# A change to a kernel

A Trainium2 kernel in raw Bass. Each change is traced through the code before it is run; then its result is given, and at the end why.

## The inputs

From the reference program:

~~~python
D_MODEL = 1024
BATCH = 1
SEQ = 1024
DEPTH = 2
GRID_W = 64
CTX_LEN = 256
HEAD_DIM = 64
ROPE_THETA = 10000.0
EPS = 1e-6
Q_BLOCK = 128
NEG_INF = -1e30
ATTN_SCALE = HEAD_DIM ** -0.5
A_HEADS = 8
A_KV_HEADS = 2
B_HEADS = 8
B_KV_HEADS = 2
B_WINDOW = 128
C_WIDTH = 512
C_CONV = 31
D_HEADS = 8
NA_KH = 8
NA_KW = 16
A_Q = A_HEADS * HEAD_DIM
A_KV = A_KV_HEADS * HEAD_DIM
B_Q = B_HEADS * HEAD_DIM
B_KV = B_KV_HEADS * HEAD_DIM
D_W = D_HEADS * HEAD_DIM
EVEN_WIDTHS = (A_Q, A_KV, A_KV, A_Q, B_Q, B_KV, B_KV, B_Q)
ODD_WIDTHS = (C_WIDTH, C_WIDTH, C_WIDTH, D_W, D_W, D_W, D_W)
EVEN_IN = sum(EVEN_WIDTHS)
ODD_IN = sum(ODD_WIDTHS)
EVEN_MIX = A_Q + B_Q
ODD_MIX = C_WIDTH + D_W
DEPTH_2 = 1
CHUNK = 64
N_MIXERS = 4
GLA_HEADS = 4
GLA_DK = (D_MODEL // 2) // GLA_HEADS
GLA_DV = D_MODEL // GLA_HEADS
GLA_GATE_RANK = 16
GLA_TAU = 16.0
GLA_IN = 2 * GLA_HEADS * GLA_DK + 2 * GLA_HEADS * GLA_DV + GLA_GATE_RANK
POOL_WINDOWS = (2, 4, 8, 16)
POOL_GROUPS = len(POOL_WINDOWS)
def setup_inputs(seed=0):
    out = dict(first_inputs(seed))
    for name, value in second_inputs(seed + 1).items():
        if name != "x":
            out[name + "_2"] = value
    return out
def setup_inputs(seed=0):
    import zlib
    import numpy as np
    out = dict(_drawn_inputs(seed))
    spreads = {}
    factors = {'mod_b': 3.976,
     'norm_g': 5.072,
     'a_q_gain': 8.0,
     'a_k_gain': 8.0,
     'b_sink': 8.0,
     'c_dw_b': 8.0,
     'c_ln_g': 7.54,
     'c_ln_b': 8.0,
     'd_rpb': 8.0,
     'ffn_norm_w_2': 4.266,
     'final_norm_w_2': 2.838,
     'gla_norm_w_2': 4.95,
     'ffn_conv_b_2': 4.321}
    for name, (base, spread) in spreads.items():
        noise = np.random.default_rng([zlib.crc32(name.encode()), seed]).standard_normal(out[name].shape)
        drawn = base * np.exp(spread * noise) if base else spread * noise
        out[name] = __import__('jax').numpy.asarray(drawn.astype(out[name].dtype))
    for name, factor in factors.items():
        out[name] = (out[name] * factor).astype(out[name].dtype)
    return out
~~~

## The kernel

This version passes the check below. Parts that the changes do not touch are left out, as marked.

~~~python
from contextlib import ExitStack
import concourse.bass as bass
from concourse import mybir
from concourse.alu_op_type import AluOpType as ALU
ACT = mybir.ActivationFunctionType
F32 = mybir.dt.float32
AX_X = mybir.AxisListType.X
P = 128
LAT, CTX, D = 1024, 256, 1024
TOK = LAT + CTX
KT = D // P
BANK = 512
SLOT = 3 * BANK
HEADS, DH, QT = 8, 64, LAT // P
EPS = 1e-6
WSLOTS = 4
UP_T, DOWN_K = 44, 22
GH, GDV, CHUNK, NCH = 4, 256, 64, LAT // 64
CONV = 31
PAD = CONV // 2
GRID = 64
# ... lines 22 to 28 stand in the diff
    GBASE[_n] = NW
    NW += _c
VEC = [("c", 16), ("mod_b", 48), ("norm_g", 16), ("q_gain", 1), ("k_gain", 1), ("sink", 8), ("conv_w", 4 * CONV),
       ("conv_b", 4), ("ln_g", 4), ("ln_b", 4), ("final_g", 8), ("mix_g", 8), ("ffn_g", 8), ("out_g", 8),
# ... lines 33 to 40 left out
def product_tiles():
    out = [("mod0", "mod", 0), ("n0", "nrm", 0)]
    for ph in ("evA", "evB"):
        for m in range(5):
            out.append((ph, "qk", m))
            if ph == "evA" and m >= 1:
                out.append((ph, "ssq", m - 1))
        out += [(ph, "v", i) for i in range(TOK // P)]
        if ph == "evA":
            out.append((ph, "ssq", 4))
        out += [(ph, "gate", m) for m in range(4)]
    out += [("evO", "res", m) for m in range(KT)]
    out += [("n1", "nrm", 0)]
    for j in range(4):
        out += [("od", "cgl", j), ("od", "cv", j)]
    out += [("od", "v", i) for i in range(TOK // P)]
    out += [("od", "cg", j) for j in range(4)]
    out += [("od", "dq", j) for j in range(4)]
    out += [("od", "dk", j) for j in range(4)]
    out += [("od", "dg", j) for j in range(4)]
    out += [("od", "lnm", 0), ("od", "lnv", 0)]
    out += [("odO", "res", m) for m in range(KT)]
# ... lines 63 to 69 left out
    out += [("glaO", "res", m) for m in range(KT)]
    out += [("n4", "nrm", 0)]
    out += [("up", "up", m) for m in range(UP_T)]
    out += [("down", "res", m) for m in range(KT)]
    out += [("n5", "nrm", 0)]
# ... lines 75 to 87 stand in the diff
            for i, j in enumerate(range(0, nt, 4)):
                st["T"].append((tg, u, j, min(4, nt - j), "act" if i else "dve"))
                tg += 1
        v = s - 4
        if 0 <= v < n and v % heads_per_group == heads_per_group - 1:
# ... lines 93 to 104 stand in the diff
        def sb(name, shape):
            return ctx.enter_context(nc.sbuf_tensor(name, shape, F32))
        def sem(name):
            return ctx.enter_context(nc.semaphore(name))
        XL = sb("x_lat", [P, KT, LAT])
        XC = sb("x_ctx", [P, KT * CTX])
# ... lines 111 to 114 left out
        SC = sb("silu_c", [P, KT, 2])
        MOD = sb("modulation", [P, 2, 24, 2])
# ... lines 117 to 120 left out
        NSINK = sb("negated_sink", [P, HEADS])
        MODRAW = sb("modulation_raw", [P, 24, 2])
        ARENA = 41760
        A = sb("arena", [P, ARENA])
        expanded = nc.dram_tensor("expanded_bias", (HEADS, RPB_ROWS, GRID, GRID), F32, kind="Internal").ap()
        ps = ctx.enter_context(nc.psum_tensor("ps", [P, 8 * BANK], F32))
        def area(off, *shape):
            n = 1
            for x in shape:
                n *= x
            assert off + n <= ARENA, (off, n)
            v = A[:, off:off + n]
            if len(shape) == 2:
                v = v.rearrange("p (a b) -> p a b", a=shape[0])
            return v
        def vcol(name, i=0, n=1):
            return V[:, VOFF[name] + i:VOFF[name] + i + n]
        W = area(0, WSLOTS, KT * P).rearrange("p s (k m) -> p s k m", k=KT)
        H = area(4096, KT, TOK)
        QK = area(14336, 5, TOK)
        VE = area(20736, TOK // P, P)
        G = area(22016, KT, TOK)
        ROPE = area(32256, 2, LAT)
        SCR = 34304
        SQ = area(SCR, 2, TOK)
        RS = area(SCR + 2 * TOK, TOK)
        SW = area(SCR + 3 * TOK, LAT)
        U = area(14336, 4, LAT + 2 * PAD)
        CG = area(18552, 4, LAT)
        DQ = area(22648, 4, LAT)
        DK = area(26744, 4, TOK)
        DV = area(31864, TOK // P, 512)
        DG = area(36984, 4, LAT)
        BT = area(4096, 2, HEADS * D_LOCAL)
        HG = area(4096, KT, LAT)
        GQT = area(12288, 4, LAT)
        GKT = area(16384, 4, LAT)
        GV = area(20480, QT, D)
        GR = area(28672, KT, LAT)
        GLR = area(36864, LAT)
        SMASK = area(37888, LAT)
        S01 = area(38912, 2, LAT)
        STATE = area(40960, 2, GDV)
        ACTV = area(12288, DOWN_K, LAT)
        FACC = area(34816, 4, LAT)
        WD = [area(38912, DOWN_K, P), area(0, DOWN_K, P)]
        SG = area(36984, LAT)
        ZERO = area(41080, CTX)
# ... lines 169 to 171 left out
        def NSQ(ph, k):
            return {"n0": SQ, "n1": SQ, "n2": area(14336, 2, LAT), "n3": area(14336, 2, LAT),
                    "n4": area(12288, 2, LAT), "n5": area(4096, 2, LAT)}[ph][:, k % 2, :]
        def NRS(ph):
            return {"n0": RS, "n1": RS, "n2": area(18552, LAT), "n3": area(18552, LAT), "n4": area(14336, LAT),
                    "n5": area(6144, LAT)}[ph]
        def up_ffn(m):
            return m // 2 + (m % 2) * DOWN_K
        w_in = [sem(f"weights_in_slot{i}") for i in range(WSLOTS)]
        w_mod = sem("mod_weights_used")
        ps_ready = sem("product_ready")
        ps_free = [sem(f"product_slot{i}_free") for i in range(2)]
        dve_done = sem("dve_step")
        act_done = sem("act_step")
        pool_done = sem("pool_step")
# ... lines 187 to 190 left out
        bmask_in = sem("band_mask_in")
        dmask_in = [sem(f"grid_mask_in{i}") for i in range(2)]
        bias_in = [sem(f"bias_rows_in{i}") for i in range(2)]
        bias_ready = sem("bias_ready")
# ... lines 195 to 200 stand in the diff
        ms_ready = sem("mean_square_ready")
        sd_ready = sem("root_ready")
        hn = sem("normed_ready")
        h_ready = sem("h_ready")
        qk_done = sem("qk_ready")
# ... lines 206 to 236 left out
        def tile(ph, kind, i=0):
            t = TINDEX[(ph, kind, i)]
            return t, slot(t)
        NORM_CTX = ("n0", "n1")
# ... lines 241 to 248 left out
        sq_order = [("n0", 8), ("evA", 5), ("n1", 8), ("ln", 4), ("n2", 8), ("n3", 8), ("glaN", 8), ("n4", 8), ("n5", 8)]
# ... lines 250 to 252 left out
            b += n
        ms_order = [("n0", 1), ("evA", 5), ("n1", 1), ("ln", 1), ("n2", 1), ("n3", 1), ("glaN", 4), ("n4", 1), ("n5", 1)]
        MS_BASE, b = {}, 0
        for name, n in ms_order:
# ... lines 257 to 273 stand in the diff
            u["nt"] = len(u["v"])
            u["gate"] = (qcol, qcol + P)
            return u
        BM = area(SCR + 4 * 640 + BANK, 1152)
# ... lines 278 to 289 stand in the diff
                u["mask"] = BM[:, 640:1152] if qt == QT - 1 else BM[:, (128 if qt == 0 else 0):640]
            return u
        def unit_d(qt, h):
            hp = 64 * (h % 2)
            b0 = D_BASE[qt] * GRID
            u = {"h": h, "q": DQ[hp:hp + 64, h // 2, qt * P:(qt + 1) * P]}
            kk = DK[hp:hp + 64, h // 2, :]
            u["chunks"] = [(0, DK[hp:hp + 64, h // 2, b0:b0 + 512], 512),
                           (512, DK[hp:hp + 64, h // 2, b0 + 512:b0 + 640], 128),
                           (640, DK[hp:hp + 64, h // 2, LAT:TOK], CTX)]
            u["span"] = (0, D_LOCAL + CTX)
# ... lines 301 to 305 left out
        att_units = {
            "A": [unit_a(q, h, False) for q in range(QT) for h in range(HEADS)]
            + [unit_a(q, h, True) for q in range(2) for h in range(HEADS)],
            "B": [unit_b(q, h, False) for q in range(QT) for h in range(HEADS)]
            + [unit_b(q, h, True) for q in range(2) for h in range(HEADS)],
            "D": [unit_d(q, h) for q in range(QT) for h in range(HEADS)],
        }
        att = {}
# ... lines 314 to 320 stand in the diff
                          (lambda a, b: G[:, 4:8, a:b]) if name == "B" else
                          (lambda a, b: DG[:, :, a:b]),
                  "sink": name == "B"}
            at["tb"] = [6 * BANK] if name == "A" else [6 * BANK, 2 * BANK]
            at["t_free"] = [sem(f"att{name}_t_free{i}") for i in range(len(at["tb"]))]
            for s in ("scores", "maxed", "exped", "t_ready", "pv", "normed", "sink_in", "sink_out", "mixed"):
                at[s] = sem(f"att{name}_{s}")
            att[name] = at
        TB, OB = 6 * BANK, 7 * BANK
        def tbank(at, tg):
            return at["tb"][tg % len(at["tb"])]
        def tfree(at, tg):
            nb = len(at["tb"])
            return at["t_free"][tg % nb], tg // nb + 1
        def tgs(at, u):
            return [x for st in at["plan"] for x in st["T"] if x[1] == u]
        def weights_done(g):
            ph = next(n for n, c in STREAM if GBASE[n] <= g < GBASE[n] + c)
# ... lines 339 to 347 stand in the diff
                key = ((ph, "cgl" if i % 2 == 0 else "cv", i // 2) if i < 8 else (ph, "v", TOK // P - 1) if i < 12 else
                       (ph, ("cg", "dq", "dk", "dg")[(i - 12) // 4], i % 4))
            elif ph == "gla":
                key = ((ph, "k", i) if i < 4 else (ph, "v", QT - 1) if i < 8 else (ph, "v", 2 * QT - 1) if i < 12 else
# ... lines 352 to 354 left out
            else:
                key = (ph, "res", i)
            return ps_ready, TINDEX[key] + 1
        block = ctx.enter_context(nc.Block())
        @block.sync
        def _(sp):
            for dst, src in ((V[:, :], vec), (CST[:, :], consts)):
                sp.dma_start(dst, src).then_inc(loads, 16)
            def load_weight(g):
                if g >= WSLOTS:
                    s, v = weights_done(g - WSLOTS)
                    sp.wait_ge(s, v)
                sp.dma_start(A[:, (g % WSLOTS) * 1024:(g % WSLOTS + 1) * 1024], wall[g]).then_inc(w_in[g % WSLOTS], 16)
            for g in range(WSLOTS):
# ... lines 369 to 372 left out
            for g in range(WSLOTS, NW):
                if g == GBASE["evO"]:
                    sp.wait_ge(qk_done, 10)
                    sp.dma_start(BM, bmask).then_inc(bmask_in, 16)
                load_weight(g)
            for m in range(KT):
                if m == 0:
                    sp.wait_ge(gm_ready, 8)
                    sp.wait_ge(ps_ready, TINDEX[("glaO", "res", 0)] + 1)
                if m == 1:
                    sp.wait_ge(ps_ready, TINDEX[("up", "up", UP_T - 1)] + 1)
                if m >= 2:
                    sp.wait_ge(ps_ready, TINDEX[("down", "res", m - 2)] + 1)
                sp.dma_start(WD[m % 2], wdown[m].rearrange("p (k m) -> p k m", k=DOWN_K)).then_inc(down_in[m % 2], 16)
            for k in range(KT):
                sp.wait_ge(h_ready, H_READY_OUT + k + 1)
                sp.dma_start(out[:, k, :], XL[:, k, :]).then_inc(outs, 16)
            sp.wait_ge(outs, 16 * KT)
        @block.gpsimd
# ... lines 392 to 397 stand in the diff
            def bias(cls):
                s = cls % 2
                qt = D_CLASS.index(cls)
                if cls == 0:
                    pool.wait_ge(table_in, 16)
                    pool.wait_ge(ps_ready, TINDEX[("od", "dg", 3)] + 1)
                    pool.wait_ge(mix_ready, 4)
                if cls >= 2:
                    last = max(i for i in range(QT) if D_CLASS[i] == cls - 2)
                    pool.wait_ge(att["D"]["maxed"], (last + 1) * HEADS)
                for half in range(2):
                    e = D_BASE[qt] - 2 * qt - half + 7 + 2
                    for h in range(HEADS):
# ... lines 411 to 416 left out
                for h in range(HEADS):
                    dst = BT[:, s, h * D_LOCAL:(h + 1) * D_LOCAL]
                    pool.tensor_tensor(dst, dst, XC[:, s * D_LOCAL:(s + 1) * D_LOCAL], ALU.add).then_inc(bias_ready, 1)
            for cls in range(5):
# ... lines 421 to 427 stand in the diff
            pool.dma_start(GSMALL_2, wgate2).then_inc(small_in, 16)
        @block.tensor
        def _(pe):
# ... lines 431 to 433 left out
            def wait_weight(g):
                pe.wait_ge(w_in[g % WSLOTS], 16 * (g // WSLOTS + 1))
            def product(key, g, rhs, chunks, k_ready=None):
                t, o = tile(*key)
                wait_weight(g)
                wait_slot(t)
                for k in range(KT):
                    if k_ready:
                        pe.wait_ge(*k_ready(k))
                    for c, n in chunks:
                        mm = pe.matmul(ps[:, o + c:o + c + n], W[:, g % WSLOTS, k, :], rhs(k, c, n),
                                       start=(k == 0), stop=(k == KT - 1))
                mm.then_inc(ps_ready, 1)
            full = ((0, 512), (512, 512), (LAT, CTX))
# ... lines 448 to 450 left out
            def norm_sums(ph):
                t, o = tile(ph, "nrm")
                wait_slot(t)
                for k in range(KT):
                    pe.wait_ge(sq_ready, SQ_BASE[ph] + k + 1)
                    for c, n in (full if ph in NORM_CTX else lat):
# ... lines 457 to 459 left out
                mm.then_inc(ps_ready, 1)
            def group_sums(ph, i, mat, parts, chunks, o, sqs):
                for j in range(parts):
                    for c, n in chunks:
# ... lines 464 to 467 left out
            t, o = tile("mod0", "mod")
            for m in range(24):
                wait_weight(m)
                for k in range(KT):
                    mm = pe.matmul(ps[:, o + 2 * m:o + 2 * m + 2], W[:, m % WSLOTS, k, :], SC[:, k, :],
# ... lines 473 to 475 left out
            pe.nop().then_inc(ps_ready, 1)
            norm_sums("n0")
            def even_half(ph, first):
                g0 = GBASE[ph]
                def ssq(m):
                    t, o = tile(ph, "ssq", m)
                    wait_slot(t)
                    pe.wait_ge(sq_ready, SQ_BASE["evA"] + m + 1)
                    for c, n in full:
                        mm = pe.matmul(ps[:, o + c:o + c + n], BONES, SQ[:, m % 2, c:c + n], start=True, stop=True)
                    mm.then_inc(ps_ready, 1)
                for m in range(5):
                    product((ph, "qk", m), g0 + m, hrow, full, (lambda k: (h_ready, k + 1)) if first and m == 0 else None)
# ... lines 489 to 491 left out
                for i in range(TOK // P):
                    t, o = tile(ph, "v", i)
                    wait_slot(t)
                    for k in range(KT):
                        mm = pe.matmul(ps[:, o:o + P], H[:, k, i * P:(i + 1) * P], W[:, (g0 + 5) % WSLOTS, k, :],
                                       start=(k == 0), stop=(k == KT - 1))
                    mm.then_inc(ps_ready, 1)
                if first:
                    ssq(4)
                for m in range(4):
                    product((ph, "gate", m), g0 + 6 + m, hrow, full)
            def attention(name, t_next):
                at = att[name]
                units = at["units"]
                for s in range(2):
                    pe.wait_ge(ps_free[s], (t_next + 1 - s) // 2)
                for st in at["plan"]:
                    def scores(i):
                        u = units[st["S"]]
                        c, k, n = u["chunks"][i]
                        o = (st["S"] % 2) * SLOT
                        if i == 0 and st["S"] >= 2:
                            pe.wait_ge(at["exped"], st["S"] - 1)
                        mm = pe.matmul(ps[:, o + c:o + c + n], u["q"], k, start=True, stop=True)
                        if i == len(u["chunks"]) - 1:
                            mm.then_inc(at["scores"], 1)
                    def wait_bank(tg):
                        if tg >= len(at["tb"]):
                            pe.wait_ge(*tfree(at, tg - len(at["tb"])))
                        return tbank(at, tg)
                    def transposes(i):
                        tg, u, j, n, _ = st["T"][i]
                        if i == 0:
                            pe.wait_ge(at["exped"], u + 1)
                        tb = wait_bank(tg)
                        for x in range(n):
                            mm = pe.transpose(ps[:, tb + x * P:tb + (x + 1) * P],
                                              at["P"][:, u % 2, (j + x) * P:(j + x + 1) * P], IDENT)
                        mm.then_inc(at["t_ready"], 1)
                    def values(j0, j1):
                        v = st["PV"]
                        u = units[v]
                        if j0 == 0:
                            for x in tgs(at, v):
                                pe.wait_ge(*tfree(at, x[0]))
                            if v % HEADS == 0 and v:
                                pe.wait_ge(at["normed"], v // HEADS)
# ... lines 539 to 543 left out
                    ns = len(units[st["S"]]["chunks"]) if st["S"] is not None else 0
                    nt = units[st["PV"]]["nt"] if st["PV"] is not None else 0
                    for i in range(max(ns, 2)):
                        if i < ns:
                            scores(i)
                        if i < min(len(st["T"]), 2):
# ... lines 550 to 552 left out
                    if len(st["T"]) > 2:
                        transposes(2)
                    if st["OT"]:
                        tg, g = st["OT"]
                        pe.wait_ge(at["normed"], g + 1)
                        tb = wait_bank(tg)
# ... lines 559 to 589 stand in the diff
                for x, kind in enumerate(("cgl", "cv")):
                    first = j == 0 and x == 0
                    product(("od", kind, j), g0 + 2 * j + x, hrow, lat, (lambda k: (h_ready, 8 + k + 1)) if first else None)
            for i in range(4):
                wait_weight(g0 + 8 + i)
            for i in range(TOK // P):
                t, o = tile("od", "v", i)
                wait_slot(t)
                for k in range(KT):
                    mm = pe.matmul(ps[:, o:o + 512], H[:, k, i * P:(i + 1) * P], W[:, :, k, :],
                                   start=(k == 0), stop=(k == KT - 1))
                mm.then_inc(ps_ready, 1)
            for x, kind in enumerate(("cg", "dq", "dk", "dg")):
                for j in range(4):
                    product(("od", kind, j), g0 + 12 + 4 * x + j, hrow, full if kind == "dk" else lat)
            t, o = tile("od", "lnm")
# ... lines 606 to 610 left out
            mm.then_inc(ps_ready, 1)
            t, o = tile("od", "lnv")
# ... lines 613 to 619 left out
            mm.then_inc(ps_ready, 1)
            pe.wait_ge(g_ready, G_BASE["od_end"])
            attention("D", TINDEX[("odO", "res", 0)])
            pe.wait_ge(att["D"]["mixed"], QT)
            pe.wait_ge(mix_ready, 4)
            for m in range(KT):
                product(("odO", "res", m), GBASE["odO"] + m,
# ... lines 627 to 631 left out
            g0 = GBASE["gla"]
            for m in range(4):
                product(("gla", "k", m), g0 + m, hg, lat, (lambda k: (h_ready, 24 + k + 1)) if m == 0 else None)
# ... lines 635 to 640 left out
            mm.then_inc(ps_ready, 1)
            pe.wait_ge(glr_ready, 1)
            for m in range(4):
# ... lines 644 to 647 left out
                mm.then_inc(ps_ready, 1)
# ... lines 649 to 651 left out
                for n in range(4 * m, 4 * m + 4):
# ... lines 653 to 655 left out
                    for k in range(KT):
                        mm = pe.matmul(ps[:, o:o + 512], HG[:, k, i * P:(i + 1) * P], W[:, :, k, :],
                                       start=(k == 0), stop=(k == KT - 1))
                    mm.then_inc(ps_ready, 1)
            for m in range(4):
                product(("gla", "q", m), g0 + 12 + m, hg, lat)
            for m in range(8):
                product(("gla", "r", m), g0 + 16 + m, hg, lat)
# ... lines 664 to 675 left out
            steps = GH * NCH
# ... lines 677 to 700 left out
            for h in range(GH):
# ... lines 702 to 709 left out
                mm.then_inc(ps_ready, 1)
# ... lines 711 to 716 left out
            for m in range(KT):
# ... lines 718 to 726 left out
                mm.then_inc(ps_ready, 1)
            norm_sums("n5")
        @block.scalar
        def _(act):
            count = [0]
            def link(ins):
                count[0] += 1
                ins.then_inc(act_done, 1)
                act.wait_ge(act_done, count[0])
            def ready(ph, kind, i=0):
                t, o = tile(ph, kind, i)
                act.wait_ge(ps_ready, t + 1)
# ... lines 739 to 762 left out
            act.activation(SC[:, :, :], vcol("c", 0, 16).rearrange("p (k a) -> p k a", a=2), ACT.Silu).then_inc(silu_c, 1)
# ... lines 764 to 767 left out
            def even_half(ph, first):
                for m in range(5):
                    t, o = ready(ph, "qk", m)
                    if first:
                        if m >= 2:
                            act.wait_ge(ps_ready, TINDEX[(ph, "ssq", m - 2)] + 1)
                        act.activation(QK[:, m, :], ps[:, o:o + TOK], ACT.Copy)
                        act.activation(SQ[:, m % 2, :], ps[:, o:o + TOK], ACT.Square).then_inc(sq_ready, 1)
                        act.wait_ge(sq_ready, SQ_BASE["evA"] + m + 1)
                        act.nop().then_inc(ps_free[t % 2], 1)
                        if m >= 1:
                            root("evA", m - 1, RS)
                    else:
# ... lines 781 to 783 left out
                        act.nop().then_inc(raw_ready, 1)
                if first:
                    root("evA", 4, RS)
                for m in range(4):
                    t, o = ready(ph, "gate", m)
                    act.activation(G[:, (0 if first else 4) + m, :], ps[:, o:o + TOK], ACT.Silu).then_inc(ps_free[t % 2], 1)
            def attention(name):
                at = att[name]
                units = at["units"]
                for st in at["plan"]:
                    if st["X"] is not None:
# ... lines 795 to 799 left out
                        if u >= 2 and not masked:
                            act.wait_ge(at["t_ready"], tgs(at, u - 2)[-1][0] + 1)
# ... lines 802 to 808 left out
                    for tg, u, j, n, eng in st["T"]:
                        if eng == "act":
                            act.wait_ge(at["t_ready"], tg + 1)
                            act.activation(at["PT"][:, u % 2, j * P:(j + n) * P], ps[:, tbank(at, tg):tbank(at, tg) + n * P], ACT.Copy)\
                               .then_inc(tfree(at, tg)[0], 1)
# ... lines 814 to 821 left out
            for j in range(4):
# ... lines 823 to 827 left out
                act.nop().then_inc(ps_free[t % 2], 1)
            def evac(key, dst, n, func=ACT.Copy, scale=1.0):
# ... lines 830 to 832 left out
                act.nop().then_inc(g_ready, 1)
# ... lines 834 to 866 left out
            act.nop().then_inc(glr_ready, 1)
# ... lines 868 to 885 left out
            for h in range(GH):
                act.wait_ge(kt_ready, h + 1)
                act.activation(GKT[:, h, :], ps[:, TB:TB + LAT], ACT.Copy).then_inc(kt_free, 1)
# ... lines 889 to 896 left out
            for h in range(GH):
                for j in range(2):
                    if j:
                        act.wait_ge(sq_used, SQU_BASE["glaN"] + h + 1)
                    elif h:
                        act.wait_ge(ps_ready, TINDEX[("glaN", "ssq", h - 1)] + 1)
# ... lines 903 to 919 left out
        def _(dve):
            count = [0]
            def link(ins):
                count[0] += 1
                ins.then_inc(dve_done, 1)
                dve.wait_ge(dve_done, count[0])
            def ready(ph, kind, i=0):
                t, o = tile(ph, kind, i)
                dve.wait_ge(ps_ready, t + 1)
# ... lines 929 to 935 left out
            def norm(ph, gain=None, dst=None):
                t, o = ready(ph, "nrm")
                full = ph in NORM_CTX
# ... lines 939 to 950 left out
            def finish_mod(layer, src):
                mb = vcol("mod_b", 24 * layer, 24).unsqueeze(2).to_broadcast([P, 24, 2])
                link(dve.tensor_tensor(MOD[:, layer], src, mb, ALU.add))
                ng = vcol("norm_g", 8 * layer, 8).unsqueeze(2).to_broadcast([P, KT, 2])
                dve.scalar_tensor_tensor(MA[:, layer], MOD[:, layer, 8:16, :], 1.0, ng, ALU.add, ALU.mult).then_inc(mod_ready, 1)
            dve.wait_ge(loads, 64)
            link(dve.tensor_scalar(GQ[:, :], vcol("q_gain"), scale_q, None, ALU.mult))
            t, o = ready("mod0", "mod")
            finish_mod(0, ps[:, o:o + 48].rearrange("p (m a) -> p m a", a=2))
# ... lines 960 to 963 left out
            def rope(m):
                if n_rope[0]:
                    dve.wait_ge(qk_done, n_rope[0])
                n_rope[0] += 1
                x = QK[:, m, 0:LAT]
                link(dve.stream_shuffle(SW, x, [i ^ 1 for i in range(32)]))
                link(dve.tensor_tensor(x, x, ROPE[:, 0, :], ALU.mult))
                link(dve.tensor_tensor(SW, SW, ROPE[:, 1, :], ALU.mult))
                dve.tensor_tensor(x, x, SW, ALU.add).then_inc(qk_done, 1)
            def even_half(ph, first):
                if first:
                    dve.wait_ge(rope_in, 16)
                def qknorm(m):
                    t, o = ready(ph, "ssq", m)
                    mean_square("evA", m, o, t, RS, TOK, DH)
                    dve.wait_ge(sq_ready, SQ_BASE["evA"] + m + 1)
                    gain = GQ[:, 0:1] if m < 4 else vcol("k_gain")
                    link(dve.scalar_tensor_tensor(QK[:, m, :], QK[:, m, :], gain, RS, ALU.mult, ALU.mult))
# ... lines 982 to 989 left out
                for i in range(TOK // P):
                    t, o = ready(ph, "v", i)
                    if not first and i == 0:
                        dve.wait_ge(att["A"]["pv"], 80)
# ... lines 994 to 998 left out
            def attention(name):
                at = att[name]
                units = at["units"]
                for st in at["plan"]:
                    if st["NORM"] is not None:
                        g = st["NORM"]
                        s = g % 2
                        dve.wait_ge(at["pv"], (g + 1) * HEADS)
                        dve.wait_ge(at["exped"], (g + 1) * HEADS)
                        if at["sink"]:
                            dve.wait_ge(at["sink_out"], g + 1)
                            link(dve.tensor_tensor(ST[:, s, 2, :], ST[:, s, 2, :], ST[:, s, 3, :], ALU.add))
                        link(dve.reciprocal(ST[:, s, 2, :], ST[:, s, 2, :]))
                        dve.tensor_tensor(at["ON"].rearrange("p (h d) -> p h d", d=DH),
                                          ps[:, OB:OB + 512].rearrange("p (h d) -> p h d", d=DH),
                                          ST[:, s, 2, :].unsqueeze(2).to_broadcast([P, HEADS, DH]), ALU.mult)\
                           .then_inc(at["normed"], 1)
                    for tg, u, j, n, eng in st["T"]:
                        if eng == "dve":
                            dve.wait_ge(at["t_ready"], tg + 1)
                            dve.tensor_copy(at["PT"][:, u % 2, j * P:(j + n) * P], ps[:, tbank(at, tg):tbank(at, tg) + n * P])\
                               .then_inc(tfree(at, tg)[0], 1)
                    if st["OT"]:
                        tg, g = st["OT"]
                        a, b = units[g * HEADS]["gate"]
                        dve.wait_ge(at["t_ready"], tg + 1)
                        gv = at["gate"](a, b)
                        tb = tbank(at, tg)
                        dve.tensor_tensor(gv, ps[:, tb:tb + 512].rearrange("p (m q) -> p m q", m=4), gv, ALU.mult)\
# ... lines 1028 to 1039 stand in the diff
                        g, h = divmod(u, HEADS)
                        c0, c1 = un["span"]
                        o = (u % 2) * SLOT
                        dve.wait_ge(at["scores"], u + 1)
                        mx, nm = ST[:, g % 2, 0, h:h + 1], ST[:, g % 2, 1, h:h + 1]
                        if un["mask"] is None:
                            if at["sink"]:
                                link(dve.tensor_reduce(mx, ps[:, o + c0:o + c1], AX_X, ALU.max))
                            else:
                                dve.tensor_reduce(nm, ps[:, o + c0:o + c1], AX_X, ALU.max, negate=True).then_inc(at["maxed"], 1)
                        else:
                            pt = at["P"][:, u % 2, 0:c1 - c0]
                            if u >= 2:
                                dve.wait_ge(at["t_ready"], tgs(at, u - 2)[-1][0] + 1)
                            if un["mask"] == "grid":
                                cls = D_CLASS[g]
                                dve.wait_ge(bias_ready, cls * HEADS + h + 1)
                                link(dve.tensor_tensor_reduce(pt[:, 0:D_LOCAL], ps[:, o:o + D_LOCAL],
                                                              BT[:, cls % 2, h * D_LOCAL:(h + 1) * D_LOCAL], 1.0, -3e38,
                                                              ALU.add, ALU.max, mx))
                                link(dve.tensor_tensor_reduce(pt[:, D_LOCAL:D_LOCAL + CTX], ps[:, o + D_LOCAL:o + c1],
                                                              ZERO, 1.0, mx, ALU.add, ALU.max, nm))
                                dve.tensor_scalar(nm, nm, -1.0, None, ALU.mult).then_inc(at["maxed"], 1)
                            else:
                                link(dve.tensor_tensor_reduce(pt, ps[:, o + c0:o + c1], un["mask"], 1.0, -3e38,
                                                              ALU.add, ALU.max, mx))
                        if at["sink"]:
                            dve.scalar_tensor_tensor(nm, mx, -1.0, NSINK[:, h:h + 1], ALU.mult, ALU.min).then_inc(at["maxed"], 1)
                            if h == HEADS - 1:
                                dve.wait_ge(at["maxed"], u + 1)
                                dve.tensor_tensor(ST[:, g % 2, 3, :], ST[:, g % 2, 1, :], vcol("sink", 0, 8), ALU.add)\
                                   .then_inc(at["sink_in"], 1)
# ... lines 1072 to 1079 stand in the diff
            def residual(ph, gated):
                for m in range(KT):
                    t, o = ready(ph, "res", m)
                    if gated is None:
                        dve.tensor_tensor(XL[:, m, :], ps[:, o:o + LAT], XL[:, m, :], ALU.add).then_inc(ps_free[t % 2], 1)
                    else:
                        if gated == 0:
                            dve.scalar_tensor_tensor(XCv[:, m, :], ps[:, o + LAT:o + TOK], MOD[:, 0, 16 + m, 1:2], XCv[:, m, :],
                                                     ALU.mult, ALU.add)
                        dve.scalar_tensor_tensor(XL[:, m, :], ps[:, o:o + LAT], MOD[:, gated, 16 + m, 0:1], XL[:, m, :],
# ... lines 1090 to 1096 stand in the diff
                t, o = ready("od", "cv", j)
                dve.wait_ge(sig_ready, j + 1)
                dve.tensor_tensor(U[:, j, PAD:PAD + LAT], ps[:, o:o + LAT], SG, ALU.mult).then_inc(ps_free[t % 2], 1)
                dve.wait_ge(ps_free[t % 2], t // 2 + 1)
                dve.engine_nop().then_inc(u_done, 1)
            for j in range(4):
# ... lines 1103 to 1106 left out
                link(dve.tensor_scalar(acc, U[:, j, 0:LAT], V[:, w:w + 1], vcol("conv_b", j), ALU.mult, ALU.add))
                for k in range(1, CONV):
                    link(dve.scalar_tensor_tensor(acc, U[:, j, k:k + LAT], V[:, w + k:w + k + 1], acc, ALU.mult, ALU.add))
                dve.tensor_copy(U[:, j, PAD:PAD + LAT], acc).then_inc(conv_done, 1)
            t, o = ready("od", "lnm")
# ... lines 1112 to 1116 left out
            t, o = ready("od", "lnv")
# ... lines 1118 to 1124 left out
            dve.wait_ge(mix_ready, 4)
            dve.wait_ge(g_ready, G_BASE["od_end"])
            link(dve.memset(ZERO, 0.0))
            attention("D")
            residual("odO", 1)
            norm("n2", "final_g", lambda k: XL[:, k, :])
            norm("n3", "mix_g", lambda k: HG[:, k, :])
            dve.wait_ge(pool_done, 2)
            for m in range(4):
                t, o = ready("gla", "z", m)
                if m:
                    dve.wait_ge(kd_ready, m)
                link(dve.tensor_scalar(S01[:, 0, :], ps[:, o:o + LAT], vcol("gate_b", m), None, ALU.add))
                dve.engine_nop().then_inc(ps_free[t % 2], 1)
                dve.engine_nop().then_inc(zb_ready, 1)
                dve.wait_ge(sp_ready, m + 1)
                link(dve.scalar_tensor_tensor(S01[:, 1, :], S01[:, 0, :], 0.0, S01[:, 1, :], ALU.min, ALU.subtract))
                link(dve.tensor_tensor_scan(S01[:, 0, :], SMASK, S01[:, 1, :], 0.0, ALU.mult, ALU.add))
# ... lines 1143 to 1148 left out
            for i in range(GH * NCH):
# ... lines 1150 to 1155 left out
                kv = ps[:, (i % 4) * BANK:(i % 4) * BANK + GDV]
# ... lines 1157 to 1161 left out
            for h in range(GH):
# ... lines 1163 to 1166 left out
                for j in range(2):
                    x = HG[:, 2 * h + j, :]
                    link(dve.scalar_tensor_tensor(x, x, vcol("gla_g", 2 * h + j), S01[:, 1, :], ALU.mult, ALU.mult))
# ... lines 1170 to 1172 left out
            for m in range(UP_T):
# ... lines 1174 to 1176 left out
                link(dve.scalar_tensor_tensor(FACC[:, m % 4, 1:LAT], ps[:, o:o + LAT - 1], vcol("ffn_w", 3 * i + 1),
# ... lines 1178 to 1187 left out
def kernel(**inputs):
    import numpy as np
    import concourse.bacc as bacc
    from concourse.bass_utils import run_bass_kernel_spmd as run
    x = {k: np.asarray(v) for k, v in inputs.items()}
    def tiles(w):
        k, m = w.shape
        return w.reshape(k // P, P, m // P, P).transpose(2, 1, 0, 3).reshape(m // P, P, k)
    def cols(v):
        return v.reshape(-1, P).T
    even = x["ev_w_in"][0]
    parts = {}
    at = 0
# ... lines 1201 to 1203 left out
    order = np.concatenate([np.arange(h * DH, (h + 1) * DH) for t in range(4) for h in (t, t + 4)])
    ev = {s: np.concatenate([parts[s + "q"][:, order], parts[s + "k"], parts[s + "v"], parts[s + "g"]], axis=1) for s in "ab"}
    od = tiles(x["od_w_in"][0])
    cv, cgl, cg, dq, dk, dv, dg = (od[4 * i:4 * i + 4] for i in range(7))
# ... lines 1208 to 1214 stand in the diff
    wdown = tiles(x["ffn_w_down_2"][0])
    wglr = x["gla_w_in_2"][0][:, 3072:].reshape(KT, P, 16).transpose(1, 0, 2).reshape(P, KT * 16)
    vec = np.concatenate([
        np.stack([cols(x["c"][0]), cols(x["c_ctx"])], axis=2).reshape(P, 16),
        cols(x["mod_b"].reshape(-1)), cols(x["norm_g"].reshape(-1)),
        np.tile(x["a_q_gain"][0], 2)[:, None], np.tile(x["a_k_gain"][0], 2)[:, None],
        np.broadcast_to(x["b_sink"][0][None], (P, 8)),
        x["c_dw_w"][0].reshape(CONV, 4, P).transpose(2, 1, 0).reshape(P, 4 * CONV), cols(x["c_dw_b"][0]),
        cols(x["c_ln_g"][0]), cols(x["c_ln_b"][0]), cols(x["final_g"]), cols(x["mix_norm_w_2"][0]),
        cols(x["ffn_norm_w_2"][0]), cols(x["final_norm_w_2"]), cols(x["gla_b_gate_2"][0]), cols(x["gla_norm_w_2"][0]),
        x["ffn_conv_w_2"][0].reshape(3, UP_T, P).transpose(2, 1, 0).reshape(P, 3 * UP_T), cols(x["ffn_conv_b_2"][0])], axis=1)
    def feature_major(a):
        return a[0].T.reshape(KT, P, -1).transpose(1, 0, 2)
    f = np.float32
    consts = np.concatenate([np.eye(P), np.ones((P, P)), np.kron(np.eye(2), np.ones((64, 64)))], axis=1).astype(f)
    pos = np.arange(LAT)
    freqs = (f(10000.0) ** (-np.arange(0, DH // 2, 2, dtype=f) / f(DH // 2))).astype(f)
    ang = np.concatenate([(pos // GRID).astype(f)[:, None] * freqs, (pos % GRID).astype(f)[:, None] * freqs], axis=1)
    pair = (np.arange(P) % DH) // 2
    sign = np.where(np.arange(P) % 2 == 0, -1.0, 1.0)[:, None]
    ropes = np.stack([np.cos(ang).T[pair], np.sin(ang).T[pair] * sign], axis=1).astype(f)
    p, c = np.arange(P)[:, None], np.arange(384)[None]
    band = np.where((c >= p) & (c <= p + 256), 0.0, -1e30)
    zero = np.zeros((P, CTX))
    bmask = np.concatenate([band, zero, band[:, :256], zero], axis=1).astype(f)
    dmask = np.zeros((5, P, 10, GRID), f)
    cs = np.clip(np.arange(GRID) - 8, 0, GRID - 16)[:, None]
    kc = np.arange(GRID)[None]
    in_cols = (kc >= cs) & (kc < cs + 16)
    for cls in range(5):
        qt = D_CLASS.index(cls)
        for half in range(2):
            rs = min(max(2 * qt + half - 4, 0), 8)
            for i in range(10):
                row_in = rs <= D_BASE[qt] + i < rs + 8
                dmask[cls, 64 * half:64 * half + 64, i] = np.where(in_cols & row_in, 0.0, -1e30)
    dmask = dmask.reshape(5, P, D_LOCAL)
    rpb = np.zeros((8, RPB_ROWS, 31), f)
    rpb[:, 2:17] = x["d_rpb"][0]
    rpb = np.pad(rpb.reshape(1, -1), ((0, 0), (RPB_PAD, RPB_PAD)))
# ... lines 1255 to 1257 left out
    arrays = {k: np.ascontiguousarray(v) for k, v in arrays.items()}
# ... lines 1259 to 1263 left out
    return got.transpose(1, 0, 2).reshape(D, LAT).T[None]
~~~

## The check

Each version is built for the chip and then run in the instruction-level simulator with its race detector on. The run must end, and the outputs must be finite and agree with the reference within bounds. A version can fail by a data race, a semaphore race, a deadlock, NaN or inf, wrong values, a read of memory that it has not written, or a refusal by the build. The simulator fills memory that was never written with NaN and refuses most reads of bytes that still belong to an earlier tile.

## Change 1, to the kernel above

~~~diff
--- before.py
+++ after.py
@@ -22,7 +22,7 @@
 D_LOCAL = 10 * GRID
 D_BASE = [min(max(2 * j - 4, 0), 6) for j in range(QT)]
 D_CLASS = [0, 1, 2, 2, 2, 2, 3, 4]
-STREAM = [("mod0", 24), ("evA", 10), ("mod1", 24), ("evB", 10), ("evO", 8), ("od", 28), ("odO", 8),
+STREAM = [("mod0", 24), ("evA", 10), ("evB", 10), ("evO", 8 + 24), ("od", 28), ("odO", 8),
           ("gla", 24), ("glaO", 8), ("up", UP_T)]
 GBASE, NW = {}, 0
 for _n, _c in STREAM:
@@ -75,13 +75,13 @@
     return out
 TILES = product_tiles()
 TINDEX = {key: t for t, key in enumerate(TILES)}
-def attention_plan(units, heads_per_group, mods=0):
+def attention_plan(units, heads_per_group):
     n = len(units)
     groups = n // heads_per_group
-    steps, tg, done_mods = [], 0, 0
+    steps, tg = [], 0
     for s in range(n + 6):
         st = {"S": s if s < n else None, "T": [], "PV": s - 3 if 0 <= s - 3 < n else None,
-              "NORM": None, "OT": None, "MOD": None, "X": s - 1 if 0 <= s - 1 < n else None}
+              "NORM": None, "OT": None, "X": s - 1 if 0 <= s - 1 < n else None}
         u = s - 2
         if 0 <= u < n:
             nt = units[u]["nt"]
@@ -93,12 +93,8 @@
             st["NORM"] = v // heads_per_group
             st["OT"] = (tg, v // heads_per_group)
             tg += 1
-        if mods and s % heads_per_group == 5 and done_mods < mods:
-            st["MOD"] = (tg, done_mods)
-            tg += 1
-            done_mods += 3
         steps.append(st)
-    assert done_mods == mods and groups * heads_per_group == n
+    assert groups * heads_per_group == n
     return steps
 def program(nc, wall, wdown, wglr, wgate2, vec, xl_in, xc_in, consts, ropes, bmask, dmask, rpb, out):
     with ExitStack() as ctx:
@@ -195,6 +191,9 @@
         down_in = [sem(f"down_weights_in{i}") for i in range(2)]
         silu_c = sem("silu_c_ready")
         mod_ready = sem("modulation_ready")
+        mod1_ready = sem("layer1_modulation_sums_ready")
+        mod1_free = sem("layer1_modulation_sums_read")
+        keys_ready = sem("keys_of_each_half_ready")
         x_done = sem("residual_written")
         sq_ready = sem("squares_ready")
         sq_used = sem("squares_summed")
@@ -257,17 +256,18 @@
             MS_BASE[name] = b
             b += n
         scale_q = DH ** -0.5
+        KZ = [QK[:, 4, :], area(39936, TOK)]
         def unit_a(qt, h, ctx_q):
-            hp = 64 * (h // 4)
+            kz = KZ[h // 4]
             qcol = (LAT if ctx_q else 0) + qt * P
-            u = {"h": h, "q": QK[hp:hp + 64, h % 4, qcol:qcol + P]}
+            u = {"h": h, "q": QK[:, h % 4, qcol:qcol + P]}
             vs = slice(64 * (h // 4), 64 * (h // 4) + 64)
             if ctx_q:
-                u["chunks"] = [(0, QK[hp:hp + 64, 4, LAT:TOK], CTX)]
+                u["chunks"] = [(0, kz[:, LAT:TOK], CTX)]
                 u["v"] = [VE[:, QT + i, vs] for i in range(2)]
                 u["span"] = (0, CTX)
             else:
-                u["chunks"] = [(c, QK[hp:hp + 64, 4, c:c + n], n) for c, n in ((0, 512), (512, 512), (LAT, CTX))]
+                u["chunks"] = [(c, kz[:, c:c + n], n) for c, n in ((0, 512), (512, 512), (LAT, CTX))]
                 u["v"] = [VE[:, i, vs] for i in range(TOK // P)]
                 u["span"] = (0, TOK)
             u["mask"] = None
@@ -278,12 +278,12 @@
         def unit_b(qt, h, ctx_q):
             u = unit_a(qt, h, ctx_q)
             if not ctx_q:
-                hp = 64 * (h // 4)
+                kz = KZ[h // 4]
                 vs = slice(64 * (h // 4), 64 * (h // 4) + 64)
                 lo, hi = max(qt - 1, 0), min(qt + 2, QT)
                 w = (hi - lo) * P
-                u["chunks"] = [(BANK - w, QK[hp:hp + 64, 4, lo * P:hi * P], w),
-                               (BANK, QK[hp:hp + 64, 4, LAT:TOK], CTX)]
+                u["chunks"] = [(BANK - w, kz[:, lo * P:hi * P], w),
+                               (BANK, kz[:, LAT:TOK], CTX)]
                 u["span"] = (BANK - w, BANK + CTX)
                 u["v"] = [VE[:, i, vs] for i in list(range(lo, hi)) + [QT, QT + 1]]
                 u["nt"] = len(u["v"])
@@ -314,7 +314,7 @@
         for name, units in att_units.items():
             width = {"A": TOK, "B": 640, "D": D_LOCAL + CTX}[name]
             base = SCR if name != "D" else 14336
-            at = {"units": units, "plan": attention_plan(units, HEADS, 24 if name == "A" else 0),
+            at = {"units": units, "plan": attention_plan(units, HEADS),
                   "P": area(base, 2, width), "PT": area(base + 2 * width, 2, width),
                   "ON": area(base + 4 * width, BANK),
                   "gate": (lambda a, b: G[:, 0:4, a:b]) if name == "A" else
@@ -339,9 +339,8 @@
             i = g - GBASE[ph]
             if ph == "mod0":
                 return w_mod, i + 1
-            if ph == "mod1":
-                tg = next(st["MOD"][0] for st in att["A"]["plan"] if st["MOD"] and st["MOD"][1] == 3 * (i // 3))
-                return att["A"]["t_ready"], tg + 1
+            if ph == "evO":
+                return (ps_ready, TINDEX[(ph, "res", i // 4)] + 1) if i % 4 == 0 else (mod1_ready, i // 4 + 1)
             if ph in ("evA", "evB"):
                 key = (ph, "qk", i) if i < 5 else (ph, "v", TOK // P - 1) if i == 5 else (ph, "gate", i - 6)
             elif ph == "od":
@@ -392,6 +391,14 @@
         def _(pool):
             src = bass.AP(rpb.tensor, RPB_AT(0, 0), [[31, HEADS * RPB_ROWS], [-1, GRID], [1, GRID]])
             pool.dma_start(expanded.rearrange("h r q k -> (h r) q k"), src).then_inc(table_in, 16)
+            pool.memset(KZ[1][0:64, :], 0.0).then_inc(pool_done, 1)
+            for n in range(2):
+                pool.wait_ge(qk_done, 5 * (n + 1))
+                pool.tensor_copy(KZ[1][64:128, :], KZ[0][64:128, :]).then_inc(pool_done, 1)
+                pool.wait_ge(pool_done, 2 * n + 2)
+                pool.memset(KZ[0][64:128, :], 0.0).then_inc(pool_done, 1)
+                pool.wait_ge(pool_done, 2 * n + 3)
+                pool.nop().then_inc(keys_ready, 1)
             pool.wait_ge(att["B"]["mixed"], 10)
             pool.memset(U[:, :, 0:PAD], 0.0).then_inc(u_zero, 1)
             pool.memset(U[:, :, PAD + LAT:LAT + 2 * PAD], 0.0).then_inc(u_zero, 1)
@@ -421,7 +428,7 @@
                 bias(cls)
             pool.wait_ge(ps_ready, TINDEX[("odO", "res", KT - 1)] + 1)
             pool.memset(SMASK, 1.0).then_inc(pool_done, 1)
-            pool.wait_ge(pool_done, 1)
+            pool.wait_ge(pool_done, 6)
             pool.memset(SMASK.rearrange("p (c s) -> p c s", s=CHUNK)[:, :, 0:1], 0.0).then_inc(pool_done, 1)
             pool.wait_ge(bias_ready, 5 * HEADS)
             pool.dma_start(GSMALL_W, wglr).then_inc(small_in, 16)
@@ -559,31 +566,32 @@
                         for x in range(4):
                             mm = pe.transpose(ps[:, tb + x * P:tb + (x + 1) * P], at["ON"][:, x * P:(x + 1) * P], IDENT)
                         mm.then_inc(at["t_ready"], 1)
-                    if st["MOD"]:
-                        tg, m0 = st["MOD"]
-                        tb = wait_bank(tg)
-                        for m in range(m0, m0 + 3):
-                            g = GBASE["mod1"] + m
-                            wait_weight(g)
-                            for k in range(KT):
-                                mm = pe.matmul(ps[:, tb + 2 * (m - m0):tb + 2 * (m - m0) + 2], W[:, g % WSLOTS, k, :], SC[:, k, :],
-                                               start=(k == 0), stop=(k == KT - 1))
-                        mm.then_inc(at["t_ready"], 1)
                     if nt:
                         values(nt // 2, nt)
             even_half("evA", True)
             pe.wait_ge(qk_done, 5)
+            pe.wait_ge(keys_ready, 1)
             pe.wait_ge(v_ready, 10)
             attention("A", TINDEX[("evB", "qk", 0)])
             pe.wait_ge(att["A"]["exped"], len(att["A"]["units"]))
             pe.wait_ge(att["A"]["mixed"], 10)
             even_half("evB", False)
             pe.wait_ge(qk_done, 10)
+            pe.wait_ge(keys_ready, 2)
             pe.wait_ge(v_ready, 20)
             attention("B", TINDEX[("evO", "res", 0)])
             pe.wait_ge(att["B"]["mixed"], 10)
             for m in range(KT):
-                product(("evO", "res", m), GBASE["evO"] + m, lambda k, c, n: G[:, k, c:c + n], full)
+                product(("evO", "res", m), GBASE["evO"] + 4 * m, lambda k, c, n: G[:, k, c:c + n], full)
+                if m:
+                    pe.wait_ge(mod1_free, m)
+                for i in range(3):
+                    g = GBASE["evO"] + 4 * m + 1 + i
+                    wait_weight(g)
+                    for k in range(KT):
+                        mm = pe.matmul(ps[:, TB + 2 * i:TB + 2 * i + 2], W[:, g % WSLOTS, k, :], SC[:, k, :],
+                                       start=(k == 0), stop=(k == KT - 1))
+                mm.then_inc(mod1_ready, 1)
             norm_sums("n1")
             g0 = GBASE["od"]
             for j in range(4):
@@ -1028,12 +1036,6 @@
                            .then_inc(tfree(at, tg)[0], 1)
                         dve.wait_ge(*tfree(at, tg))
                         dve.engine_nop().then_inc(at["mixed"], 1)
-                    if st["MOD"]:
-                        tg, m0 = st["MOD"]
-                        dve.wait_ge(at["t_ready"], tg + 1)
-                        tb = tbank(at, tg)
-                        dve.tensor_copy(MOD[:, 1, m0:m0 + 3, :], ps[:, tb:tb + 6].rearrange("p (m a) -> p m a", a=2))\
-                           .then_inc(tfree(at, tg)[0], 1)
                     if st["S"] is not None:
                         u = st["S"]
                         un = units[u]
@@ -1072,8 +1074,6 @@
             link(dve.tensor_scalar(NSINK[:, :], vcol("sink", 0, 8), -1.0, None, ALU.mult))
             even_half("evA", True)
             attention("A")
-            link(dve.tensor_copy(MODRAW[:, :, :], MOD[:, 1]))
-            finish_mod(1, MODRAW[:, :, :])
             even_half("evB", False)
             dve.wait_ge(bmask_in, 16)
             attention("B")
@@ -1090,7 +1090,13 @@
                                                  ALU.mult, ALU.add).then_inc(ps_free[t % 2], 1)
                     dve.wait_ge(ps_free[t % 2], t // 2 + 1)
                     dve.engine_nop().then_inc(x_done, 1)
+                    if ph == "evO":
+                        dve.wait_ge(mod1_ready, m + 1)
+                        dve.tensor_copy(MODRAW[:, 3 * m:3 * m + 3, :], ps[:, TB:TB + 6].rearrange("p (m a) -> p m a", a=2))\
+                           .then_inc(mod1_free, 1)
             residual("evO", 0)
+            dve.wait_ge(mod1_free, KT)
+            finish_mod(1, MODRAW[:, :, :])
             norm("n1")
             dve.wait_ge(u_zero, 2)
             for j in range(4):
@@ -1208,7 +1214,8 @@
     gla = tiles(x["gla_w_in_2"][0][:, :3072])
     up = tiles(x["ffn_w_up_2"][0])
     wall = np.concatenate([
-        tiles(x["mod_w"][0]), tiles(ev["a"]), tiles(x["mod_w"][1]), tiles(ev["b"]), tiles(x["ev_w_out"][0]),
+        tiles(x["mod_w"][0]), tiles(ev["a"]), tiles(ev["b"]),
+        np.concatenate([tiles(x["ev_w_out"][0])[:, None], tiles(x["mod_w"][1]).reshape(KT, 3, P, D)], axis=1).reshape(-1, P, D),
         np.stack([t for pair in zip(cgl, cv) for t in pair]), dv, cg, dq, dk, dg, tiles(x["od_w_out"][0]),
         gla[4:8], gla[8:16], gla[0:4], gla[16:24], tiles(x["gla_w_out_2"][0]),
         np.stack([t for pair in zip(up[:DOWN_K], up[DOWN_K:]) for t in pair])])
~~~

### Trace

1. Hunks in order.
- STREAM: mod1's 24 weight tiles move into evO (8 + 24), interleaved.
- `attention_plan`: MOD steps removed; the `tg` numbering of attention A changes.
- Semaphores `mod1_ready`, `mod1_free`, `keys_ready` added.
- `KZ`: half 0 is `QK[:, 4, :]`, half 1 is `area(39936, TOK)`. `unit_a` and `unit_b` now read all 128 partitions of q and of a half-zeroed key.
- `weights_done`: evO cases.
- Pool: memsets and copies on KZ, five new `pool_done` increments; its later wait goes from 1 to 6.
- PE: `keys_ready` waits; modulation matmuls into bank 6 inside the evO loop.
- DVE: MOD copy leaves attention and goes to the evO residual; `finish_mod(1, ...)` now precedes `norm("n1")`.
- Host: `wall` is reordered.

2. Stream bases. mod0 0..23, evA 24..33, evB 34..43, evO 44..75, od from 76. The old od base was 24+10+24+10+8 = 76 too, so the od v product over `W[:, :, k, :]` starts at 84, a multiple of 4, as before. In evO, m=0 uses g=44 (slot 0) and 45..47 (slots 1..3); m=3 uses 56 and 57..59; m=7 uses 72 and 73..75. The host gives (8,1,P,D) joined with (8,3,P,D), reshaped to 32 tiles in that order. It matches `GBASE["evO"] + 4 * m + 1 + i`.

3. Can loads deadlock? Load 48 waits for 44: `TINDEX[(ph, "res", 0)] + 1`. Loads 49..51 wait `mod1_ready` 1. Load 76 waits for res 7, and 77..79 wait `mod1_ready` 8. Each is raised by work whose tiles are already loaded. At g=44 SP waits `qk_done` 10, which needs only evB's tiles 34..38, already issued. No cycle.

4. Bank 6. PE writes `TB + 2 * i`, columns 3072..3077; product slots end at 3072. Groups i=0,1,2 close one after the other, so a later start clears bits but not finished sums. Before group m it waits `mod1_free` m, which DVE raises in its copy m-1. DVE's copy waits `mod1_ready` m+1. First trip: no wait is needed against attention B, since PE waited `mixed` 10, and `values` waited every `tfree` of its unit. Trip 7: wait 7, then DVE raises 8. DVE waits `mod1_free` KT before `finish_mod`, and attention D's bank-6 writes follow od products gated by `h_ready`, which lies after it. No collision.

5. MODRAW gets columns 3m..3m+2, all 24 after m=7, before `finish_mod(1, MODRAW[:, :, :])` reads it. MOD[:,1] has no earlier printed reader than n1; norm's own lines are left out. `mod_ready` still reaches 2 in the same order.

6. Space under `KZ[1]`: 39936..41215, inside 41760. Attention A: P 34304..36863, PT 36864..39423, ON 39424..39935, so ON ends exactly where the keys begin. SW ends at 39168, BM is 37376..38527. ZERO (41080..41335) and DG (36984..41079) overlap it, but are written after B: DG comes from od products that PE issues behind B's scores, and ZERO's memset follows DVE's waits on `mix_ready` and `g_ready`. Lines 169 to 171 are left out.

7. Key values. q's rows 0..63 serve heads 0..3 and rows 64..127 serve heads 4..7. KZ[0] has zero on 64..127 and KZ[1] zero on 0..63, so each full contraction equals the old half. All bytes are written: context columns of QK[:, 4] by the norm or by ACT's copy, lower KZ[1] by the first memset. Operands start at partitions 0 or 64 in SBUF, a memory that GpSimd can use; copy and memset are legal there.

8. Pool count in the key section. Memset gives 1. n=0: after `qk_done` 5 the copy gives 2, wait 2, memset gives 3, wait 3, nop raises `keys_ready` 1. n=1: 4, wait 4, 5, wait 5, `keys_ready` 2. The nop follows a completed wait, so it is a sound signal. The n=1 copy overwrites bytes that A's scores read; `qk_done` 10 descends from evB products, issued after those matmuls and completing in order. ACT's rewrite of QK[:, 4] in evB descends from PE's `keys_ready` 1 wait. Ordered.

9. Who else waits on `pool_done`? Five increments now precede SMASK's. Pool: `pool.memset(SMASK, 1.0)` gives 6, `pool.wait_ge(pool_done, 6)`, and the second memset of each chunk's first column gives 7. The DVE line before the gate loop remains `dve.wait_ge(pool_done, 2)`. Formerly 2 meant both SMASK memsets done. Now 2 is met in evA by the first key copy, so DVE passes at once. It then runs `tensor_tensor_scan(S01[:, 0, :], SMASK, ...)`, reading those bytes.

10. Does something else order the memsets before that scan? Pool's memset starts after odO's last product, and DVE itself waits for that product, which orders neither after the other. Pool later issues `dma_start(GSMALL_W, ...)` with `small_in`; PE plausibly waits on it (lines 635 to 640 are left out), leading to `glr_ready` and the z products. That path could cover the first memset, because Pool waited for 6. The second memset's completion (7) is waited on by nobody printed: between it and the DMA stands only `bias_ready` 5*HEADS, raised earlier. The Trainium skill's GPSIMD page says a Pool instruction's completion gates only what waits on its semaphore and does not hold back the next one. So issuing the DMA afterwards proves nothing about the memset. The z loop's printed `kd_ready` and `sp_ready` come from other work.

11. Correction to the severity of step 10: in time, the memset very likely ends long before the scan, so values would stay right; what fails is the ordering. The semaphore itself has one incrementing engine, and value 2 has a definite source, so this is not a semaphore race.

12. Weighing. Streams, bank 6, key halves and the handshakes close. The stale threshold 2 on DVE leaves Pool's SMASK write at columns 0, 64, ... and DVE's scan read unordered, on every schedule. The forecast is a data race on SMASK. The residual doubt is whether an unseen line, or the small-weight DMA path, supplies the order.

Verdict before the run: it fails with a data race (chance of passing: 9 in 100).

### Result

The version failed with a data race.

~~~text
RaceCondition: Single-core race (core 0)
READ(arena) without proper synchronization with prior op WRITE(arena) which is Pool instruction #140, but this READ is only synchronized with Pool instructions through #139.
Prior Instruction I-628 :  PL Memset wait:S[pool_step]>=6 out=[dt.float32@arena_set+37888:[[41760, 128], [64, 16]]] mode=Const constant=0  update:S[pool_step]++1
Current Instruction I-14494 : DVE TensorScalarPtr wait:S[dve_step]>=422 out=[dt.float32@arena_set+38912:[[41760, 128], [1, 1024]]] in=[dt.float32@arena_set+37888:[[41760, 128], [1, 1024]], 0, dt.float32@arena_set+39936:[[41760, 128], [1, 1024]]] op0=AluOpType.mult reverse0=False op1=AluOpType.add reverse1=False apply_transpose=False is_tensor_scalar_addr=False is_scalar_tensor_tensor=True is_tensor_tensor_scan=True negate_second_output=False  update:S[dve_step]++1
~~~

## Trying a fix

Step 9 of the trace found this fault. Pool instruction #140 is the strided SMASK memset, which waits for pool_step 6 and raises it to 7; the DVE scan still stands behind `dve.wait_ge(pool_done, 2)`, so it is synchronized only through #139. The DVE threshold must become 7.

~~~diff
--- before.py
+++ after.py
@@ -1136,5 +1136,5 @@
             norm("n2", "final_g", lambda k: XL[:, k, :])
             norm("n3", "mix_g", lambda k: HG[:, k, :])
-            dve.wait_ge(pool_done, 2)
+            dve.wait_ge(pool_done, 7)
             for m in range(4):
                 t, o = ready("gla", "z", m)
~~~

Pool raises `pool_done` once for the first memset, twice per key half, then twice for SMASK: 1 + 4 + 2 = 7, so the scan follows both SMASK memsets. Pool reaches them after the last odO product, which waits on nothing behind this DVE wait, so no deadlock is added. The remaining risk is a use of the same semaphore in a left-out line, or a second race or value fault around the keys or bank 6 that this one hid. Chance of passing: 85 in 100.

The patched version passed the check.

The run confirms that waiting for 7 orders the DVE scan after both SMASK memsets, and no hidden race or value fault showed; the patched version was not run on a chip. The patch cures the fault and gives up nothing: the wait again names the same second memset as before the change. The forecast's "so" does not hold: the wait for 2 reaches only the first memset of `KZ[1]` and the first key copy, and the order through #139 must come by other waits. No other printed wait on `pool_done` needs mending.

## Why change 1 failed

A wait for at least a count names an event only while no earlier increments are added; before the change 2 stood for both SMASK memsets, and after it the first memset of `KZ[1]` and the first key copy already meet it. The rule comes from the code's count and the message. The Trainium skill's GPSIMD page supports a separate point: a Pool instruction's completion gates only what waits on its semaphore, so Pool's later DMA does not order the second memset. On a chip the memset has much intervening work in which to finish, so wrong values there are not shown; not run.

The trace in hindsight. The trace's forecast was right, and step 9 decided it. Step 10 also picked out the right memset, the second one. The failing run settles the doubt left in step 12: no unseen line orders that memset before the scan. Step 10's path through `small_in`, `glr_ready` and the z products rested on left-out lines; the message fits it without proving it. Step 11's claim that the values would stay right is a guess about timing, not run. The pass of the patched version bears out the counts of steps 8 and 9.

To carry over. When a change adds increments to an existing cumulative semaphore, recount every wait on it across all engines, not only the one beside the new code; an unchanged threshold can be met by the new, earlier events.
